# A change to a kernel

A Trainium2 kernel in raw Bass. Each change is traced through the code before it is run; then its result is given, and at the end why.

## The inputs

From the reference program:

~~~python
D_MODEL = 1024
BATCH = 1
SEQ = 256
DEPTH = 1
N_BRANCH = 4
BRANCH_W = D_MODEL // 4
HEAD_DIM = 64
POOL_WINDOWS = (2, 4, 8, 16)
POOL_GROUP = BRANCH_W // len(POOL_WINDOWS)
FOX_HEADS = BRANCH_W // HEAD_DIM
DSA_HEADS = BRANCH_W // HEAD_DIM
IDX_HEADS = 4
IDX_DIM = 64
DSA_TOPK = 256
CONV_W = 31
CONV_CH = BRANCH_W
N_GROUPS = 4
EXPERTS_PER_GROUP = 4
N_EXPERTS = N_GROUPS * EXPERTS_PER_GROUP
TOP_K_INNER = 2
D_FF_EXPERT = D_MODEL // 2
Q_BLOCK = 128
LN_EPS = 1e-5
NEG_INF = -1e30
DEEPNORM_ALPHA = (2.0 * DEPTH) ** 0.25
DEEPNORM_BETA = (8.0 * DEPTH) ** -0.25
SPLIT_SIZES = (
    BRANCH_W,
    FOX_HEADS * HEAD_DIM,
    FOX_HEADS * HEAD_DIM,
    FOX_HEADS * HEAD_DIM,
    FOX_HEADS,
    DSA_HEADS * HEAD_DIM,
    HEAD_DIM,
    HEAD_DIM,
    IDX_HEADS * IDX_DIM,
    IDX_DIM,
    IDX_HEADS,
    2 * CONV_CH,
    N_BRANCH * D_MODEL,
)
P_TOTAL = sum(SPLIT_SIZES)
kernel_name = "hybrid_pool_fox_dsa_conv_hmoe_deepnorm"
def setup_inputs(seed: int = 0) -> dict:
    key = jax.random.key(seed)
    ks = jax.random.split(key, 32)
    L, D = DEPTH, D_MODEL
    f32 = jnp.float32
    nrm = lambda k, shape, s: (jax.random.normal(k, shape, f32) * s)
    return {
        "x": nrm(ks[0], (BATCH, SEQ, D), 1.0),
        "ln_in_g": 1.0 + nrm(ks[1], (D,), 0.05),
        "ln_in_b": nrm(ks[2], (D,), 0.05),
        "w_in": nrm(ks[3], (L, D, P_TOTAL), D ** -0.5),
        "b_forget": 3.0 + nrm(ks[4], (L, FOX_HEADS), 0.5),
        "b_gate": nrm(ks[5], (L, N_BRANCH * D), 0.1),
        "pool_w": nrm(ks[6], (L, len(POOL_WINDOWS), POOL_GROUP, POOL_GROUP), POOL_GROUP ** -0.5),
        "pool_scale": 1.0 + nrm(ks[7], (L, BRANCH_W), 0.1),
        "conv_dw": nrm(ks[8], (L, CONV_W, CONV_CH), CONV_W ** -0.5),
        "conv_b": nrm(ks[9], (L, CONV_CH), 0.02),
        "conv_ln_g": 1.0 + nrm(ks[10], (L, CONV_CH), 0.05),
        "conv_ln_b": nrm(ks[11], (L, CONV_CH), 0.05),
        "w_branch": nrm(ks[12], (L, N_BRANCH, BRANCH_W, D), BRANCH_W ** -0.5),
        "w_out": nrm(ks[13], (L, D, D), D ** -0.5 * DEEPNORM_BETA),
        "ln1_g": 1.0 + nrm(ks[14], (L, D), 0.05),
        "ln1_b": nrm(ks[15], (L, D), 0.05),
        "router_g": nrm(ks[16], (L, D, N_GROUPS), D ** -0.5),
        "router_g_b": nrm(ks[17], (L, N_GROUPS), 0.01),
        "router_e": nrm(ks[18], (L, D, N_EXPERTS), D ** -0.5),
        "router_e_b": nrm(ks[19], (L, N_EXPERTS), 0.01),
        "expert_w_gate": nrm(ks[20], (L, N_EXPERTS, D, D_FF_EXPERT), D ** -0.5),
        "expert_w_up": nrm(ks[21], (L, N_EXPERTS, D, D_FF_EXPERT), D ** -0.5),
        "expert_w_down": nrm(ks[22], (L, N_EXPERTS, D_FF_EXPERT, D), D_FF_EXPERT ** -0.5 * DEEPNORM_BETA),
        "ln2_g": 1.0 + nrm(ks[23], (L, D), 0.05),
        "ln2_b": nrm(ks[24], (L, D), 0.05),
    }
def setup_inputs(seed=0):
    import zlib
    import numpy as np
    out = dict(_drawn_inputs(seed))
    spreads = {}
    factors = {'b_forget': 37.096,
     'b_gate': 3.403,
     'conv_b': 5.38,
     'conv_ln_g': 3.383,
     'conv_ln_b': 5.323,
     'router_g_b': 24.32,
     'router_e_b': 24.201}
    for name, (base, spread) in spreads.items():
        noise = np.random.default_rng([zlib.crc32(name.encode()), seed]).standard_normal(out[name].shape)
        drawn = base * np.exp(spread * noise) if base else spread * noise
        out[name] = __import__('jax').numpy.asarray(drawn.astype(out[name].dtype))
    for name, factor in factors.items():
        out[name] = (out[name] * factor).astype(out[name].dtype)
    return out
~~~

## The kernel

This version passes the check below. Parts that the changes do not touch are left out, as marked.

~~~python
import concourse.bass as bass
from concourse import mybir
from contextlib import ExitStack
def hybrid_trunk_kernel(nc: bass.Bass, a: dict, out: bass.AP):
    F32 = mybir.dt.float32
    I32 = mybir.dt.int32
    ALU = mybir.AluOpType
    ACT = mybir.ActivationFunctionType
    AX = mybir.AxisListType
    P = 128
    T, D = a["x"].shape[1], a["x"].shape[2]
    TB = T // P
    KC = D // P
    HALF = 512
    BW = D // 4
# ... lines 16 to 19 left out
    PADP = 16
    NB = 4
    NG = a["router_g"].shape[2]
    NE = a["router_e"].shape[2]
    EPG = NE // NG
# ... lines 25 to 30 stand in the diff
    TOPK = min(256, T // 4)
    ROUNDS = TOPK // 8
    NEG = -1e30
    TAKEN = -3e38
    EPS = 1e-5
    ALPHA = 2.0 ** 0.25
# ... lines 37 to 39 left out
    sizes = dict(pool=BW, fq=BW, fk=BW, fv=BW, ff=NH, dq=BW, dk=DH, dv=DH, iq=BW, ik=DH, iw=NH,
                 conv=2 * BW, gate=NB * D)
# ... lines 42 to 69 left out
    with ctx:
        def sb(name, shape, dt=F32):
            return ctx.enter_context(nc.sbuf_tensor(name, shape, dt))
        def sem(name):
            return ctx.enter_context(nc.semaphore(name))
        SLOTS = 6
        RING = 8
        with ExitStack() as rooms:
            rounded = [rooms.enter_context(nc.sbuf_tensor(f"rounded{i}", [P, KC * HALF], mybir.dt.float32r))
# ... lines 79 to 83 left out
        place = {0: 0, 1: KC * HALF, 2: 0, 3: 0}
        def early(part, shape, rows=P):
            n = 1
            for d in shape:
                n *= d
            at = place[part]
            place[part] += n
            assert place[part] <= (1 if part == 0 else 2) * KC * HALF
            v = (xflat if part == 3 else gflat)[0:rows, at:at + n]
            if len(shape) == 2:
                v = v.rearrange("p (a b) -> p a b", b=shape[1])
            if len(shape) == 3:
                v = v.rearrange("p (a b c) -> p a b c", b=shape[1], c=shape[2])
            return v
        hT = sb("hT", [P, KC, T])
        lnp = sb("lnp", [P, 2, D])
        hn = sb("hn", [P, TB, D])
        work = sb("work", [P, TB, D])
# ... lines 102 to 104 left out
        ident = sb("ident", [P, P])
        tri = sb("tri", [P, 3 * P])
        ln1p = sb("ln1p", [P, 2, D])
# ... lines 108 to 112 left out
        slot_no = sb("slot_no", [P, CAP])
# ... lines 114 to 129 left out
        glu = early(3, [2, T])
        hpad = early(3, [2, PADC + T])
        convy = early(3, [2, T])
        brT = early(3, [NB, 2, T])
        fs = sb("fs", [P, 6, TB, NH])
        lsb = early(0, [TB, NH, P])
        cq = sb("cq", [P, TB, NH])
        fbias0 = early(1, [NH, P])
        fbias1 = early(1, [NH, T])
        rel = early(0, [NH, T])
        score = [sb(f"score{b}", [P, (b + 1) * P]) for b in range(TB)]
        top8 = sb("top8", [P, 8])
        logit = [lflat[:, 2 * T:D].rearrange("p (h k) -> p h k", h=NH), early(3, [NH, T])]
        alibi = lflat[:, D:2 * D].rearrange("p (h k) -> p h k", h=NH)
        probT = early(3, [2, NH * P])
        tmp = probT
        smx = sb("smx", [P, 2, TB, 3, NH])
        stats = sb("stats", [P, TB, 2, 6])
# ... lines 148 to 166 stand in the diff
        bank = ctx.enter_context(nc.psum_tensor("bank", [P, 8, HALF], F32))
        def pair_bank(i):
            return bank[:, i:i + 2, :].rearrange("p a (j k) -> p (a j) k", j=2)
        s_x = [sem(f"x_loaded{t}") for t in range(TB)]
        s_vin = sem("ln_in_rows_loaded")
# ... lines 172 to 174 left out
        s_slot = [sem(f"slot{i}_loaded") for i in range(RING)]
        s_lnp = sem("ln_params_loaded")
# ... lines 177 to 235 left out
        s_mix = sem("branch_merged")
# ... lines 237 to 244 left out
        s_h1 = sem("layer1_output_ready")
        s_rtT = sem("router_logits_by_channel_in_psum")
        s_rtTo = sem("router_logits_by_channel_out")
        s_rt = sem("router_logits_in_psum")
        s_re = sem("router_exp_argument")
        s_rex = sem("router_exp_done")
        s_mask = sem("expert_mask_ready")
        s_rank = sem("ranks_in_psum")
# ... lines 253 to 264 stand in the diff
        m_u = sem("expert_up_in_psum")
        m_silu = sem("expert_silu_done")
        m_h = sem("expert_hidden_ready")
        m_hT = sem("expert_hidden_turned")
        m_hTo = sem("expert_hidden_turned_out")
        m_cT = sem("combine_turned")
# ... lines 271 to 281 stand in the diff
        s_shift = sem("last_mean_over_std_ready")
        s_zlast = sem("last_half_block_normalised")
        s_fin = sem("output_rows_ready")
        s_fin2 = sem("last_half_block_ready")
        s_out = sem("output_stored")
# ... lines 287 to 291 left out
        FIRST = [0] * RING
# ... lines 293 to 298 left out
        def slot(name, cols=HALF):
# ... lines 300 to 337 left out
        def _(sp):
            for t in range(TB):
                sp.dma_start(work[:, t, :], x_v[:, t, :]).then_inc(s_x[t], 16)
# ... lines 341 to 356 left out
            def load_bgate(t):
# ... lines 358 to 361 left out
                sp.dma_start(bgate[:, t % 2, :],
                             a["b_gate"][0][c:c + HALF].partition_broadcast(P)).then_inc(s_bg[t % 2], 16)
            for t in range(8):
# ... lines 365 to 367 left out
                sp.dma_start(slot(f"g{t}"), w_in[:, :, c:c + HALF]).then_inc(s_slot[SLOT[f"g{t}"]], 16)
# ... lines 369 to 382 left out
            sp.wait_ge(s_mix, 4 * NB)
            for e in range(RING - SLOTS):
# ... lines 385 to 391 left out
            def load_pairs(body, half, first):
                for n in range(first, BODY * 6):
                    pair, part = divmod(n, 6)
                    before, bpart = divmod(n - RING + BODY * 6, 6)
                    sp.wait_ge(PART_USED[bpart], body * BODY + before - BODY + 1)
                    load_part(sp, n % RING, half * BODY + pair, part)
            load_pairs(0, 0, RING)
            load_pairs(1, 1, 0)
            sp.wait_ge(s_np, 1)
            npass = sp.value_load(npass_i[0:1, 0:1], min_val=1, max_val=PASSES)
            with sp.If(npass > 1):
                with sp.Fori(1, npass) as again:
# ... lines 404 to 411 stand in the diff
            sp.dma_start(out_v[:, 1, 0:HALF], work[:, 1, 0:HALF]).then_inc(s_out, 16)
            sp.wait_ge(s_fin2, 1)
            sp.dma_start(out_v[:, 1, HALF:D], work[:, 1, HALF:D]).then_inc(s_out, 16)
            sp.wait_ge(s_out, 16 * 3)
        @block.gpsimd
        def _(pool):
            n = [0]
            def link(ins):
                n[0] += 1
                ins.then_inc(s_pch, 1)
                pool.wait_ge(s_pch, n[0])
            link(pool.memset(ident[:, :], 0.0))
            pool.affine_select(out=ident[:, :], in_=ident[:, :], compare_op=ALU.not_equal, fill=1.0, base=0,
# ... lines 425 to 444 left out
            def affine(t, dst, lnp, done):
                link(pool.tensor_tensor(dst[:, t, :], work[:, t, :], lnp[:, 0, :], ALU.mult))
                pool.tensor_tensor(dst[:, t, :], dst[:, t, :], lnp[:, 1, :], ALU.add).then_inc(done, 1)
# ... lines 448 to 450 left out
            pool.dma_start(rbias[:, 0:NG], a["router_g_b"][0].partition_broadcast(P)).then_inc(s_small, 16)
            pool.dma_start(rbias[:, NG:NG + NE], a["router_e_b"][0].partition_broadcast(P)).then_inc(s_small, 16)
# ... lines 453 to 455 left out
            pool.wait_ge(s_lnp, 32)
# ... lines 457 to 464 left out
            for name in ("s_val", "s_conv"):
                for q in range(4):
                    c = slice(q * QUARTER, (q + 1) * QUARTER)
                    pool.wait_ge(s_whi[name], q + 1)
                    pool.tensor_tensor(rounded[SLOT[name]][:, c], ring[:, SLOT[name], c],
                                       rounded[ROUNDED_AT[name]][:, c], ALU.subtract).then_inc(s_wlo[name], 1)
            def tile_rest(t):
                for q in range(4):
                    c = slice(q * QUARTER, (q + 1) * QUARTER)
                    pool.wait_ge(s_hi, 4 * t + q + 1)
                    pool.tensor_tensor(rounded[SLOT[f"g{t}"]][:, c], ring[:, SLOT[f"g{t}"], c],
                                       rounded[tile_part(t, 0)][:, c], ALU.subtract).then_inc(s_lo[1], 1)
            def gate_bias(t):
                dq, nb = divmod(t, NB)
                pool.wait_ge(s_bg[t % 2], 16 * (t // 2 + 1))
                pool.wait_ge(s_gout, 2 * (t + 1))
                g = gates[:, dq, :].rearrange("p (t n c) -> p t n c", t=TB, n=NB)[:, :, nb, :]
                pool.tensor_tensor(g, g, bgate[:, t % 2, :].unsqueeze(1).broadcast_to([P, TB, HALF]),
                                   ALU.add).then_inc(s_gbias, 1)
# ... lines 484 to 487 left out
            for q in range(4):
                c = slice(q * QUARTER, (q + 1) * QUARTER)
                pool.wait_ge(s_wbhi, q + 1)
                pool.tensor_tensor(rounded[SLOT["wb1"]][:, c], ring[:, SLOT["wb1"], c],
                                   rounded[WB_PART[1][0]][:, c], ALU.subtract).then_inc(s_wblo[1], 1)
            for j in range(2):
                for q in range(4):
                    c = slice(q * QUARTER, (q + 1) * QUARTER)
# ... lines 496 to 510 stand in the diff
            def root(t):
                nln[0] += 1
                act.wait_ge(s_var, nln[0])
                act.activation(mv[:, t, 3:4], mv[:, t, 2:3], ACT.Sqrt).then_inc(s_std, 1)
            def turned_rows(t, turned, bk, gain, bias, done, k0=0):
# ... lines 516 to 525 left out
            act.dma_start(bforget[:, :], a["b_forget"][0].partition_broadcast(P)).then_inc(s_bf, 16)
            act.dma_start(lnp[:, 0, :], a["ln_in_g"].partition_broadcast(P)).then_inc(s_lnp, 16)
            act.dma_start(lnp[:, 1, :], a["ln_in_b"].partition_broadcast(P)).then_inc(s_lnp, 16)
# ... lines 529 to 544 left out
            act.activation(iqT[:, :, :], u, ACT.Copy).then_inc(s_uout["iq"], 1)
# ... lines 546 to 552 left out
            act.activation(hT_part[0], hT[:, :, :], ACT.Copy).then_inc(s_hThi, 1)
# ... lines 554 to 563 left out
            act.activation(misc[:, :, :], u[:, :, 0:DH + 2 * NH], ACT.Copy).then_inc(s_uout["misc"], 1)
# ... lines 565 to 568 left out
            act.activation(dqT[:, :, :], u, ACT.Copy, scale=SCALE).then_inc(s_uout["dq"], 1)
# ... lines 570 to 584 left out
            act.activation(fqT[:, :, :], u, ACT.Copy, scale=SCALE).then_inc(s_uout["fq"], 1)
            u = unit("fk")
            act.activation(fkT[:, :, :], u, ACT.Copy).then_inc(s_uout["fk"], 1)
            unit_rounded("s_conv", 6)
            u = unit("fv")
            act.activation(fv[:, :, :], u, ACT.Copy).then_inc(s_uout["fv"], 1)
# ... lines 591 to 600 left out
            def turned(kc):
# ... lines 602 to 607 left out
                act.activation(probT[:, kc, :], bank[:, 6, :], ACT.Copy).then_inc(s_pTo, 1)
            def branch(i):
                act.wait_ge(s_pv, 2 * (i + 1))
                act.activation(brT[:, 1 + i], bank[:, 7, :].rearrange("p (j t) -> p j t", j=2),
                               ACT.Copy).then_inc(s_att, 1)
            def gate_out(t, b):
# ... lines 614 to 616 left out
                act.activation(g[:, b, nb, :], bank[:, b, :], ACT.Copy).then_inc(s_gout, 1)
# ... lines 618 to 620 left out
            act.activation(poolv[:, :, PADP:PADP + T], u, ACT.Copy).then_inc(s_uout["pool"], 1)
# ... lines 622 to 676 left out
            act.dma_start(ln1p[:, 0, :], a["ln1_g"][0].partition_broadcast(P)).then_inc(s_lnp, 16)
            act.dma_start(ln1p[:, 1, :], a["ln1_b"][0].partition_broadcast(P)).then_inc(s_lnp, 16)
# ... lines 679 to 693 left out
            def merged_rounded(i):
                act.wait_ge(s_mT, i + 1)
                act.activation(merged_part[0][:, 2 * i:2 * i + 2, :],
                               bank[:, 4 + i % 2, :].rearrange("p (c t) -> p c t", c=2), ACT.Copy)\
                    .then_inc(s_mTo, 1)
            def w_out_rounded(j, quarters):
                loaded(act, f"wo{j}")
                for q in quarters:
                    c = slice(q * QUARTER, (q + 1) * QUARTER)
                    act.activation(rounded[WO_PART[j][0]][:, c], ring[:, SLOT[f"wo{j}"], c], ACT.Copy)\
                        .then_inc(s_wohi, 1)
            act.wait_ge(s_up, 2 * NB)
# ... lines 706 to 708 left out
            act.wait_ge(s_up, 4 * NB)
            w_out_rounded(1, range(0, 2))
            merged_rounded(2)
            w_out_rounded(1, range(2, 4))
            merged_rounded(3)
            root(0)
            turned_rows(0, s_zT, 4, "ln1_g", "ln1_b", s_h1Ta)
# ... lines 716 to 736 stand in the diff
            act.activation(work[:, 1, HALF:D], acc[:, 1, HALF:D], ACT.Identity, bias=mv[:, 1, 5:6],
                           scale=mv[:, 1, 4:5]).then_inc(s_zlast, 1)
        @block.tensor
        def _(pe):
            def stay_warm(bk, n):
                for _ in range(n):
                    pe.transpose(bank[:, bk, 0:P], ident[:, :], ident[:, :])
# ... lines 744 to 746 left out
            pe.transpose(bank[:, 4, 0:NIN], vrows[0:NIN, :], ident[0:NIN, 0:NIN]).then_inc(s_vT, 1)
            def turn_rows(ready, bk, done):
                for t in range(TB):
                    pe.wait_ge(ready, t + 1)
                    for k in range(KC):
                        c = k % (KC // 2)
                        last = pe.transpose(bank[:, bk + 2 * t + k // (KC // 2), c * P:(c + 1) * P],
                                            work[:, t, k * P:(k + 1) * P], ident[:, :])
# ... lines 755 to 835 left out
            pe.transpose(bank[:, 7, 0:NROW], vrows[:, :], ident[0:NROW, 0:NROW]).then_inc(s_vT, 1)
# ... lines 837 to 958 left out
            def turn_merged(i):
                pe.wait_ge(s_mix, 8 * (i // 2 + 1))
# ... lines 961 to 970 left out
            def out_part(j, t, k0, k1):
                if k0 == 0:
                    pe.wait_ge(s_mix, 13 + 2 * t + j)
# ... lines 974 to 985 left out
            for dq in range(2):
                w = [rounded_slot(i) for i in WB_PART[dq]]
                for t in range(TB):
                    for n in range(NB):
                        if i < 2:
                            pe.wait_ge(s_gout, 16)
                        if t == 0:
                            pe.wait_ge(s_wblo[dq], n + 1)
                            pe.wait_ge(s_brlo, NB if n == 3 else NB - 1)
                        if i >= 4:
                            pe.wait_ge(s_mix, i - 3)
# ... lines 997 to 1016 left out
            for t in range(TB):
# ... lines 1018 to 1020 left out
                for k in range(KC):
                    last = pe.matmul(bank[0:NG + NE, t, 0:P], rw[:, k, :], hT[:, k, t * P:(t + 1) * P],
                                     start=(k == 0), stop=(k == KC - 1))
                last.then_inc(s_rtT, 1)
            for t in range(TB):
                pe.wait_ge(s_rtTo, t + 1)
                last = pe.transpose(bank[:, 2, t * 32:t * 32 + NG + NE], lgT[0:NG + NE, t * P:(t + 1) * P],
                                    ident[0:NG + NE, 0:NG + NE])
# ... lines 1029 to 1031 left out
            mask = rt[:, 12, :, :]
            o = bank[:, 1, 0:TB * NE]
            pe.matmul(o[:, 0:TB * NE], tri[:, P:2 * P], mask.rearrange("p t e -> p (t e)"),
                      start=True, stop=False)
            pe.matmul(o[:, NE:2 * NE], tri[:, 2 * P:3 * P], mask[:, 0, :], start=False, stop=True)\
                .then_inc(s_rank, 1)
# ... lines 1038 to 1116 stand in the diff
            def chain(ins):
                n[0] += 1
                ins.then_inc(s_dch, 1)
                return n[0]
            def link(ins):
                dve.wait_ge(s_dch, chain(ins))
            nln = [0]
            def half_stats(t, src, i):
                link(dve.bn_stats(stats[:, t, i, :], src))
            def row_var(t, parts):
                link(dve.bn_aggr(mv[:, t, 0:2], stats[:, t, 0:parts, :]))
                dve.tensor_scalar(mv[:, t, 2:3], mv[:, t, 1:2], EPS, None, ALU.add).then_inc(s_var, 1)
            def row_stats(t, src, width):
                parts = (width + HALF - 1) // HALF
                for i in range(parts):
                    w = width // parts
                    last = dve.bn_stats(stats[:, t, i, :], src[:, i * w:(i + 1) * w])
                link(last)
                row_var(t, parts)
# ... lines 1136 to 1144 left out
            for t in range(TB):
                inverse_std(t)
                normalise(t, work[:, t, :], work[:, t, :]).then_inc(s_z, 1)
# ... lines 1148 to 1162 left out
            dve.tensor_tensor(hT_part[1], hT[:, :, :], hT_part[0], ALU.subtract).then_inc(s_hTlo, 1)
# ... lines 1164 to 1176 left out
            dve.tensor_scalar(fs[:, 3], fs[:, 2], 1.0, None, ALU.add).then_inc(s_ls, 1)
# ... lines 1178 to 1199 left out
            def tile_rest(t):
                for q in range(4):
                    c = slice(q * QUARTER, (q + 1) * QUARTER)
                    dve.wait_ge(s_hi, 4 * t + q + 1)
                    dve.tensor_tensor(rounded[SLOT[f"g{t}"]][:, c], ring[:, SLOT[f"g{t}"], c],
                                      rounded[tile_part(t, 0)][:, c], ALU.subtract).then_inc(s_lo[0], 1)
# ... lines 1206 to 1208 left out
            dve.scalar_tensor_tensor(out=fs[:, 5], in0=fs[:, 0], scalar=0.0, in1=fs[:, 4],
                                     op0=ALU.min, op1=ALU.subtract).then_inc(s_lsb, 1)
# ... lines 1211 to 1223 left out
            dve.scalar_tensor_tensor(out=fbias1[:, :, :], in0=pair_bank(0), scalar=-1.0,
                                     in1=causal[:, :].unsqueeze(1).broadcast_to([P, NH, T]),
                                     op0=ALU.mult, op1=ALU.add).then_inc(s_cumo, 1)
# ... lines 1227 to 1287 left out
            dve.tensor_tensor(hpad[:, :, PADC:PADC + T], bank[:, 3, :].rearrange("p (c t) -> p c t", c=2),
                              glu[:, :, :], ALU.mult).then_inc(s_uout["conva"], 1)
# ... lines 1290 to 1337 left out
            for q in range(4):
                c = slice(q * QUARTER, (q + 1) * QUARTER)
                link(dve.tensor_copy(rounded[WB_PART[0][0]][:, c], ring[:, SLOT["wb0"], c]))
                dve.tensor_tensor(rounded[SLOT["wb0"]][:, c], ring[:, SLOT["wb0"], c],
                                  rounded[WB_PART[0][0]][:, c], ALU.subtract).then_inc(s_wblo[0], 1)
            dve.wait_ge(s_cbr, 1)
            split_branch(3)
            def merged_rest(i):
                dve.wait_ge(s_mTo, i + 1)
                c = slice(2 * i, 2 * i + 2)
                dve.tensor_tensor(merged_part[1][:, c, :],
                                  bank[:, 4 + i % 2, :].rearrange("p (c t) -> p c t", c=2),
                                  merged_part[0][:, c, :], ALU.subtract).then_inc(s_mTlo, 1)
            i = 0
            for dq in range(2):
                g = gates[:, dq, :].rearrange("p (t n c) -> p t n c", t=TB, n=NB)
                for t in range(TB):
# ... lines 1355 to 1357 left out
                    for nb in range(NB):
# ... lines 1359 to 1362 left out
                        if nb:
                            link(ins)
                            dve.tensor_tensor(o, o, tmp[:, nb % 2, :], ALU.add).then_inc(s_mix, 1)
                        else:
                            ins.then_inc(s_mix, 1)
                        i += 1
                        dve.wait_ge(s_mix, i)
# ... lines 1370 to 1381 left out
            for t in range(TB):
# ... lines 1383 to 1386 left out
                normalise(t, work[:, t, :], work[:, t, :]).then_inc(s_z1, 1)
            turned_rows(1, s_zT, 4, "ln1_g", "ln1_b", s_h1Td)
            for t in range(TB):
                dve.wait_ge(s_rtT, t + 1)
                dve.tensor_copy(lgT[0:NG + NE, t * P:(t + 1) * P], bank[0:NG + NE, t, 0:P]).then_inc(s_rtTo, 1)
            dve.wait_ge(s_rt, 1)
            R = [rt[:, i] for i in range(16)]
# ... lines 1394 to 1399 left out
            def first_max(v, val, hot, s):
# ... lines 1401 to 1404 left out
                link(dve.tensor_tensor(hot, s, rv[:, 2, :].unsqueeze(2).broadcast_to([P, rows, EPG]),
# ... lines 1406 to 1412 left out
            link(dve.scalar_tensor_tensor(out=v2, in0=hot1, scalar=TAKEN, in1=v1, op0=ALU.mult, op1=ALU.add))
            first_max(v2, rv[:, 1, :], hot2, s4)
            hotg4 = hot1.rearrange("p (t r) j -> p t r j", t=TB)[:, :, 0, :].unsqueeze(3)\
                .broadcast_to([P, TB, NG, EPG])
            link(dve.tensor_tensor(chosen, hot1, hot2, ALU.add))
            dve.tensor_tensor(R[12].rearrange("p t (g j) -> p t g j", g=NG), hotg4, by_group(chosen),
                              ALU.mult).then_inc(s_mask, 1)
            top = rv[:, :, :].rearrange("p i (t r) -> p i t r", t=TB)
            link(dve.tensor_tensor(R[7][:, :, 0:NG], lg[:, :, 0:NG],
                                   top[:, 0, :, 0:1].broadcast_to([P, TB, NG]), ALU.subtract))
            dve.tensor_tensor(R[7][:, :, NG:NG + NR], top[:, 1], top[:, 0], ALU.subtract).then_inc(s_re, 1)
# ... lines 1424 to 1440 stand in the diff
            dispatch(0)
            dve.wait_ge(s_rex, 1)
            e2 = R[8][:, :, NG + 1:NG + NR]
            link(dve.tensor_reduce(R[10][:, :, 0], R[8][:, :, 0:NG], AX.X, ALU.add))
            link(dve.tensor_scalar(R[10][:, :, 1:NR], e2, 1.0, None, ALU.add))
            link(dve.reciprocal(R[10][:, :, 0:NR], R[10][:, :, 0:NR]))
            link(dve.tensor_tensor(R[9][:, :, 0:NG], R[10][:, :, 1:NR],
                                   R[10][:, :, 0:1].broadcast_to([P, TB, NG]), ALU.mult))
            link(dve.tensor_tensor(R[9][:, :, NG:2 * NG], R[9][:, :, 0:NG], e2, ALU.mult))
            for hot, c in ((hot1, 0), (hot2, NG)):
                link(dve.tensor_tensor(by_group(hot), by_group(hot), R[9][:, :, c:c + NG].unsqueeze(3)
                                       .broadcast_to([P, TB, NG, EPG]), ALU.mult))
            link(dve.tensor_tensor(by_group(hot1), by_group(hot1), by_group(hot2), ALU.add))
            link(dve.tensor_tensor(R[13].rearrange("p t (g j) -> p t g j", g=NG), hotg4, by_group(hot1),
                                   ALU.mult))
            dve.memset(npass_f[:, 0:1], 1.0)
            dve.wait_ge(s_tot, 1)
            link(dve.tensor_reduce(npass_f[:, 6:7], bank[:, 7, 0:NE], AX.X, ALU.max))
            for q in range(1, PASSES):
                last = dve.tensor_scalar(npass_f[:, q:q + 1], npass_f[:, 6:7], CAP * q + 0.5, None, ALU.is_gt)
# ... lines 1461 to 1467 stand in the diff
                for t in range(TB):
# ... lines 1469 to 1528 stand in the diff
                .then_inc(s_shift, 1)
            scaled(0, slice(0, D))
            scaled(1, slice(0, HALF))
_INS = ["x", "ln_in_g", "ln_in_b", "w_in", "b_forget", "b_gate", "pool_w", "pool_scale", "conv_dw", "conv_b",
        "conv_ln_g", "conv_ln_b", "w_branch", "w_out", "ln1_g", "ln1_b", "router_g", "router_g_b",
        "router_e", "router_e_b", "expert_w_gate", "expert_w_up", "expert_w_down", "ln2_g", "ln2_b"]
# ... lines 1535 to 1551 left out
~~~

## The check

Each version is built for the chip and then run in the instruction-level simulator with its race detector on. The run must end, and the outputs must be finite and agree with the reference within bounds. A version can fail by a data race, a semaphore race, a deadlock, NaN or inf, wrong values, a read of memory that it has not written, or a refusal by the build. The simulator fills memory that was never written with NaN and refuses most reads of bytes that still belong to an earlier tile. The race detector takes semaphore waits and drains, with what follows from them, as order. Queue order serves between TensorE's matmuls and transposes, except in the row-tile case below; on another engine it does not order a compute instruction's write after an earlier compute instruction's read, whatever the distance. It also counts as data races, when nothing orders them, two engines on one PSUM bank and 32-partition quadrant, reads included; two matmuls from different row tiles of one tiling mode into one bank and quadrant; and two Pool instructions in which different Q7 cores both read or both write the same 16 partitions, the cores being counted from each operand's start partition. A wait on an engine's compute instruction covers its earlier compute instructions. Most reads of SBUF or PSUM bytes last written under another tensor's name are refused, padding included.

## Change 1, to the kernel above

~~~diff
--- before.py
+++ after.py
@@ -25,6 +25,7 @@
     DFF = a["expert_w_gate"].shape[3]
     FC = DFF // P
     PAIRS = NE // 2
+    GROUPS = NE // 4
     BODY = 4
     CAP = 64
     PASSES = T // CAP
@@ -148,19 +149,30 @@
         mv = sb("mv", [P, TB, 6])
         lgT = early(2, [T])
         lg = early(2, [TB, NG + NE])
-        xg = early(2, [KC, P])
+        xg = early(2, [KC, 2 * P])
         rt = early(2, [16, TB, NE])
         rq = early(2, [5, TB * (NG + NE)])
         rv = early(2, [3, TB * (NG + 1)])
-        rankp = early(2, [PASSES * PAIRS + 1, TB, 2])
-        wpair = early(2, [PASSES * PAIRS, TB, 2])
-        disp = early(2, [TB, 2, CAP])
-        dispw = early(2, [TB, 2, CAP])
-        comb = early(2, [TB * P])
+        rankp = early(2, [PASSES * GROUPS + 1, TB, 4])
+        wpair = early(2, [PASSES * PAIRS + 1, TB, 2])
+        wcur = early(2, [TB, 2])
+        wslot = early(2, [1])
         silu_g = early(2, [DFF])
+        assert place[2] <= KC * HALF
+        moe_r = rounded[RING + 1]
+        moe_at = [0]
+        def moe_rounded(n):
+            moe_at[0] += n
+            return moe_r[:, moe_at[0] - n:moe_at[0]]
+        disp = moe_rounded(TB * 4 * CAP).rearrange("p (t e s) -> p t e s", t=TB, e=4)
+        comb = moe_rounded(2 * TB * P).rearrange("p (i n) -> p i n", i=2)
+        yhi = moe_rounded(D)
+        ylo = moe_rounded(D)
+        place[2] = KC * HALF + moe_at[0]
         hexp = early(2, [DFF])
         hexT = early(2, [FC * P])
-        yexp = early(2, [D])
+        h1lo = rounded[RING + 2][:, 0:TB * D].rearrange("p (t n) -> p t n", t=TB)
+        h1hi = rounded[RING + 2][:, TB * D:2 * TB * D].rearrange("p (t n) -> p t n", t=TB)
         npass_f = sb("npass_f", [P, 8])
         npass_i = sb("npass_i", [P, 1], I32)
         acc = hn
@@ -253,12 +265,14 @@
         s_tot = sem("expert_totals_in_psum")
         s_tab = sem("tables_ready")
         s_np = sem("passes_known")
+        s_h1hi = sem("layer1_output_rounded")
+        s_h1lo = sem("layer1_output_rest_rounded")
+        m_zero = sem("first_merge_operands_cleared")
         m_disp = sem("dispatch_ready")
-        m_dispw = sem("weighted_dispatch_ready")
+        m_wcur = sem("pair_weights_copied")
         m_xg = sem("tokens_gathered")
         m_xga = sem("gathered_out_by_scalar")
         m_xgd = sem("gathered_out_by_vector")
-        m_xg0 = sem("tokens_gathered_first_chunks")
         m_g0 = sem("expert_gate_first_chunks_used")
         m_g = sem("expert_gate_in_psum")
         m_u0 = sem("expert_up_first_chunks_used")
@@ -271,11 +285,10 @@
         m_cTo = sem("combine_turned_out")
         m_y0 = sem("expert_output_first_half_in_psum")
         m_y = sem("expert_output_in_psum")
-        m_ya = sem("expert_output_out_by_scalar")
-        m_yd = sem("expert_output_out_by_vector")
+        m_yhi = sem("expert_output_rounded")
+        m_ylo = sem("expert_output_rest_rounded")
         m_c = sem("combined_in_psum")
         m_acc = sem("residual_sum_begun_or_added_to")
-        m_stat = sem("first_half_statistics_or_residual_begun")
         s_dch = sem("vector_chain")
         s_pch = sem("gpsimd_chain")
         s_ach = sem("scalar_chain")
@@ -404,8 +417,8 @@
                     for half in range(2):
                         load_pairs(sp.snap(again * 2 + half), half, 0)
             sp.wait_ge(s_h1, TB)
-            sp.dma_start(lnp[:, 0, :], a["ln2_g"][0].partition_broadcast(P)).then_inc(s_lnp, 16)
-            sp.dma_start(lnp[:, 1, :], a["ln2_b"][0].partition_broadcast(P)).then_inc(s_lnp, 16)
+            sp.dma_start(ln1p[:, 0, :], a["ln2_g"][0].partition_broadcast(P)).then_inc(s_lnp, 16)
+            sp.dma_start(ln1p[:, 1, :], a["ln2_b"][0].partition_broadcast(P)).then_inc(s_lnp, 16)
             sp.wait_ge(s_fin, 1)
             sp.dma_start(out_v[:, 0, :], work[:, 0, :]).then_inc(s_out, 16)
             sp.wait_ge(s_fin, 2)
@@ -496,15 +509,22 @@
                     pool.wait_ge(s_wohi, 4 * j + q + 1)
                     pool.tensor_tensor(rounded[SLOT[f"wo{j}"]][:, c], ring[:, SLOT[f"wo{j}"], c],
                                        rounded[WO_PART[j][0]][:, c], ALU.subtract).then_inc(s_wolo, 1)
+            pool.wait_ge(s_mix, 4 * NB)
+            pool.memset(comb[:, :, :].bitcast(F32), 0.0).then_inc(m_zero, 1)
+            pool.memset(moe_r[:, moe_at[0] - 2 * D:moe_at[0]].bitcast(F32), 0.0).then_inc(m_ylo, 1)
             pool.wait_ge(s_lnp, 64)
             for t in range(TB):
                 pool.wait_ge(s_zT, t + 1)
                 affine(t, work, ln1p, s_h1)
+            for t in range(TB):
+                pool.wait_ge(s_h1hi, t + 1)
+                pool.wait_ge(s_rtT, TB)
+                pool.tensor_tensor(h1lo[:, t, :], work[:, t, :], h1hi[:, t, :], ALU.subtract).then_inc(s_h1lo, 1)
             pool.wait_ge(s_lnp, 96)
             pool.wait_ge(s_zlast, 1)
             o = work[:, 1, HALF:D]
-            link(pool.tensor_tensor(o, o, lnp[:, 0, HALF:D], ALU.mult))
-            pool.tensor_tensor(o, o, lnp[:, 1, HALF:D], ALU.add).then_inc(s_fin2, 1)
+            link(pool.tensor_tensor(o, o, ln1p[:, 0, HALF:D], ALU.mult))
+            pool.tensor_tensor(o, o, ln1p[:, 1, HALF:D], ALU.add).then_inc(s_fin2, 1)
         @block.scalar
         def _(act):
             nln = [0]
@@ -716,21 +736,37 @@
             root(1)
             turned_rows(0, s_zT, 4, "ln1_g", "ln1_b", s_h1Ta, KC // 2)
             turned_rows(1, s_zT, 4, "ln1_g", "ln1_b", s_h1Ta)
+            for t in range(TB):
+                act.wait_ge(s_h1, t + 1)
+                act.activation(h1hi[:, t, :], work[:, t, :], ACT.Copy).then_inc(s_h1hi, 1)
             act.wait_ge(s_re, 1)
             act.activation(rt[:, 8, :, 0:2 * NG + 1], rt[:, 7, :, 0:2 * NG + 1], ACT.Exp).then_inc(s_rex, 1)
+            def gathered(b):
+                act.activation(xg[:, 2 * b:2 * b + 2, :].rearrange("p k s -> p (k s)"), bank[:, 2, :], ACT.Copy)\
+                    .then_inc(m_xga, 1)
+            for b in (0, 2):
+                act.wait_ge(m_xg, b + 1)
+                gathered(b)
             act.wait_ge(s_np, 1)
             npass = act.value_load(npass_i[0:1, 0:1], min_val=1, max_val=PASSES)
-            act.wait_ge(m_xg0, 1)
-            act.activation(xg[:, 0:KC // 2, :].rearrange("p k s -> p (k s)"), bank[:, 2, :], ACT.Copy)\
-                .then_inc(m_xga, 1)
-            with act.Fori(0, act.snap(npass * PAIRS)) as it:
-                act.wait_ge(m_g, it + 1)
-                act.activation(silu_g[:, :], bank[:, 0, :], ACT.Silu).then_inc(m_silu, 1)
-                act.wait_ge(m_xg0, it + 2)
-                act.activation(xg[:, 0:KC // 2, :].rearrange("p k s -> p (k s)"), bank[:, 2, :], ACT.Copy)\
-                    .then_inc(m_xga, 1)
-                act.wait_ge(m_y, it + 1)
-                act.activation(yexp[:, HALF:D], bank[:, 6, :], ACT.Copy).then_inc(m_ya, 1)
+            with act.Fori(0, act.snap(npass * (PAIRS // BODY))) as body:
+                for j in range(BODY):
+                    it = body * BODY + j
+                    group = body * (BODY // 2) + j // 2
+                    act.wait_ge(m_g, it + 1)
+                    act.activation(silu_g[:, :], bank[:, 0, :], ACT.Silu).then_inc(m_silu, 1)
+                    act.wait_ge(m_hT, it + 1)
+                    act.activation(hexT[:, :], bank[:, 4, :], ACT.Copy).then_inc(m_hTo, 1)
+                    if j % 2:
+                        act.wait_ge(m_xg, group * 4 + 5)
+                        gathered(0)
+                    act.wait_ge(m_y0, it + 1)
+                    act.activation(yhi[:, 0:HALF], bank[:, 5, :], ACT.Copy).then_inc(m_yhi, 1)
+                    if j % 2:
+                        act.wait_ge(m_xg, group * 4 + 7)
+                        gathered(2)
+                    act.wait_ge(m_y, it + 1)
+                    act.activation(yhi[:, HALF:D], bank[:, 6, :], ACT.Copy).then_inc(m_yhi, 1)
             root(0)
             root(1)
             act.wait_ge(s_shift, 1)
@@ -1038,79 +1074,101 @@
             pe.matmul(bank[:, 7, 0:NE], tri[:, 2 * P:3 * P], mask[:, 0, :], start=True, stop=False)
             pe.matmul(bank[:, 7, 0:NE], tri[:, 2 * P:3 * P], mask[:, 1, :], start=False, stop=True)\
                 .then_inc(s_tot, 1)
-            def gather(chunks):
-                for k in chunks:
+            def gather(b):
+                for k in (2 * b, 2 * b + 1):
                     for t in range(TB):
-                        last = pe.matmul(bank[:, 2 + k // 4, (k % 4) * P:(k % 4 + 1) * P],
-                                         work[:, t, k * P:(k + 1) * P],
-                                         disp[:, t].rearrange("p e s -> p (e s)"),
-                                         start=(t == 0), stop=(t == TB - 1))
-                    if k == KC // 2 - 1:
-                        last.then_inc(m_xg0, 1)
-                    if k == KC - 1:
-                        last.then_inc(m_xg, 1)
+                        for part in (h1hi, h1lo):
+                            last = pe.matmul(bank[:, 2 + b % 2, (k % 2) * 2 * P:(k % 2 + 1) * 2 * P],
+                                             part[:, t, k * P:(k + 1) * P],
+                                             disp[:, t].rearrange("p e s -> p (e s)"),
+                                             start=(t == 0 and part is h1hi), stop=(t == TB - 1 and part is h1lo))
+                last.then_inc(m_xg, 1)
+            MERGED_IN = (5, 0, 6, 7)
+            def merge(before, half):
+                for t in range(TB):
+                    for part in (yhi, ylo):
+                        last = pe.matmul(bank[:, MERGED_IN[2 * half + t], :], comb[:, before % 2, t * P:(t + 1) * P],
+                                         part[:, half * HALF:(half + 1) * HALF], start=(part is yhi),
+                                         stop=(part is ylo))
+                    last.then_inc(m_c, 1)
             pe.wait_ge(m_disp, 1)
-            pe.wait_ge(s_h1, TB)
-            gather(range(KC))
+            pe.wait_ge(s_h1hi, TB)
+            pe.wait_ge(s_h1lo, TB)
+            gather(0)
+            gather(1)
+            pe.wait_ge(m_xga, 1)
+            gather(2)
+            pe.wait_ge(m_xgd, 1)
+            gather(3)
+            pe.wait_ge(m_zero, 1)
+            pe.wait_ge(m_ylo, 1)
             pe.wait_ge(s_np, 1)
             npass = pe.value_load(npass_i[0:1, 0:1], min_val=1, max_val=PASSES)
             with pe.Fori(0, pe.snap(npass * (PAIRS // BODY))) as body:
                 for j in range(BODY):
                     it = body * BODY + j
+                    group = body * (BODY // 2) + j // 2
                     def weights(part):
                         load = 6 * j + part
                         s = load % RING
                         each = BODY * 6 // RING
                         pe.wait_ge(s_slot[s], body * (32 * each) + FIRST[s] + 32 * (load // RING + 1))
                         return expert_slot(s)
-                    pe.wait_ge(m_xga, it + 1)
+                    own = disp[:, :, 2 * (j % 2):2 * (j % 2) + 2, :].bitcast(F32)
+                    pe.wait_ge(m_acc, it * 4 + 2)
+                    pe.wait_ge(m_wcur, it + 1)
+                    for t in range(TB):
+                        pe.transpose(bank[:, 7, t * P:(t + 1) * P], own[:, t].rearrange("p e s -> p (e s)"),
+                                     ident[:, :])
+                    for t in range(TB):
+                        last = pe.matmul(bank[:, 7, TB * P:TB * P + 2], own[:, t].rearrange("p e s -> p (e s)"),
+                                         wcur[:, t, :], start=(t == 0), stop=(t == TB - 1))
+                    last.then_inc(m_cT, 1)
                     for part in range(4):
-                        if part == 1:
-                            pe.wait_ge(m_xgd, it + 1)
+                        if part < 2:
+                            pe.wait_ge(m_xga, group * 2 + 1 + part)
+                            pe.wait_ge(m_xgd, group * 2 + 1 + part)
                         h = part % 2
                         w = weights(part)
                         for k in range(FC):
                             for e in range(2):
+                                c = P * (j % 2) + CAP * e
                                 last = pe.matmul(bank[CAP * e:CAP * e + CAP, part // 2, :],
-                                                 xg[:, FC * h + k, CAP * e:CAP * e + CAP], w[:, e, k, :],
+                                                 xg[:, FC * h + k, c:c + CAP], w[:, e, k, :],
                                                  start=(h == 0 and k == 0), stop=(h == 1 and k == FC - 1))
                         last.then_inc(PART_USED[part], 1)
-                    pe.wait_ge(m_dispw, it + 1)
-                    pe.wait_ge(m_acc, it * 4 + 1)
-                    for t in range(TB):
-                        last = pe.transpose(bank[:, 7, t * P:(t + 1) * P],
-                                            dispw[:, t].rearrange("p e s -> p (e s)"), ident[:, :])
-                    last.then_inc(m_cT, 1)
-                    pe.wait_ge(m_disp, it + 2)
-                    gather(range(0, 2))
+                    pe.wait_ge(m_silu, it + 1)
+                    pe.wait_ge(m_cTo, it + 1)
+                    for half in range(2):
+                        pe.wait_ge(m_ylo, it * 2 + half)
+                        merge(j + 1, half)
                     pe.wait_ge(m_h, it + 1)
                     for f in range(FC):
                         last = pe.transpose(bank[:, 4, f * P:(f + 1) * P], hexp[:, f * P:(f + 1) * P],
                                             ident[:, :])
                     last.then_inc(m_hT, 1)
-                    gather(range(2, 4))
+                    if j % 2:
+                        pe.wait_ge(m_disp, group + 2)
+                        gather(0)
+                        gather(1)
                     pe.wait_ge(m_hTo, it + 1)
                     for half in range(2):
                         w = weights(4 + half)
+                        pe.wait_ge(m_acc, it * 4 + 3 + 2 * half)
                         for f in range(FC):
                             for e in range(2):
                                 last = pe.matmul(bank[CAP * e:CAP * e + CAP, 5 + half, :],
                                                  hexT[:, f * P + CAP * e:f * P + CAP * e + CAP],
                                                  w[:, e, f, :], start=(f == 0), stop=(f == FC - 1))
                         last.then_inc(PART_USED[4 + half], 1)
-                        gather(range(4 + 2 * half, 6 + 2 * half))
-                        if half == 0:
-                            pe.wait_ge(m_cTo, it + 1)
-                            pe.wait_ge(m_yd, it + 1)
-                        else:
-                            pe.wait_ge(m_ya, it + 1)
-                        for t in range(TB):
-                            i = 2 * half + t
-                            if i >= 2:
-                                pe.wait_ge(m_acc, it * 4 + i)
-                            pe.matmul(bank[:, 7 if i % 2 == 0 else 4, :], comb[:, t * P:(t + 1) * P],
-                                      yexp[:, half * HALF:(half + 1) * HALF], start=True, stop=True)\
-                                .then_inc(m_c, 1)
+                        if j % 2:
+                            pe.wait_ge((m_xga, m_xgd)[half], group * 2 + 3)
+                            gather(2 + half)
+            pairs = pe.snap(npass * PAIRS)
+            pe.wait_ge(m_acc, pairs * 4 + 2)
+            for half in range(2):
+                pe.wait_ge(m_ylo, pairs * 2 + half)
+                merge(BODY + 1, half)
         @block.vector
         def _(dve):
             n = [0]
@@ -1424,17 +1482,20 @@
             dve.wait_ge(s_rank, 1)
             ranks = bank[:, 1, 0:2 * NE].rearrange("p (t e) -> p t e", t=TB)
             link(dve.tensor_tensor(R[14], ranks, R[12], ALU.mult))
-            slots = slot_no[:, :].unsqueeze(1).broadcast_to([P, 2, CAP])
-            def dispatch(it):
+            slots = slot_no[:, :].unsqueeze(1).broadcast_to([P, 4, CAP])
+            def dispatch(group):
                 for t in range(TB):
-                    r = rankp[:, bass.ds(it, 1), t, :].rearrange("p o e -> p (o e)")
-                    last = dve.tensor_tensor(disp[:, t], slots, r.unsqueeze(2).broadcast_to([P, 2, CAP]),
+                    r = rankp[:, bass.ds(group, 1), t, :].rearrange("p o e -> p (o e)")
+                    last = dve.tensor_tensor(disp[:, t], slots, r.unsqueeze(2).broadcast_to([P, 4, CAP]),
                                              ALU.is_equal)
                 last.then_inc(m_disp, 1)
+            def pair_weights(it):
+                dve.tensor_copy(wcur[:, :, :], wpair[:, bass.ds(it, 1), :, :].rearrange("p o t e -> p (o t) e"))\
+                    .then_inc(m_wcur, 1)
             def pass_ranks(q):
                 for t in range(TB):
-                    last = dve.tensor_scalar(rankp[:, q * PAIRS:(q + 1) * PAIRS, t, :],
-                                             R[14][:, t].rearrange("p (i e) -> p i e", e=2),
+                    last = dve.tensor_scalar(rankp[:, q * GROUPS:(q + 1) * GROUPS, t, :],
+                                             R[14][:, t].rearrange("p (i e) -> p i e", e=4),
                                              -1.0 - CAP * q, None, ALU.add)
                 return last
             link(pass_ranks(0))
@@ -1461,7 +1522,8 @@
             link(last)
             link(dve.tensor_reduce(npass_f[:, PASSES:PASSES + 1], npass_f[:, 0:PASSES], AX.X, ALU.add))
             dve.tensor_copy(npass_i[:, :], npass_f[:, PASSES:PASSES + 1]).then_inc(s_np, 1)
-            dve.memset(rankp[:, PASSES * PAIRS], -1.0)
+            dve.memset(rankp[:, PASSES * GROUPS], -1.0)
+            dve.memset(wpair[:, PASSES * PAIRS], 0.0)
             for q in range(PASSES):
                 if q:
                     pass_ranks(q)
@@ -1469,60 +1531,72 @@
                     last = dve.tensor_copy(wpair[:, q * PAIRS:(q + 1) * PAIRS, t, :],
                                            R[13][:, t].rearrange("p (i e) -> p i e", e=2))
             link(last)
+            def gathered(b):
+                dve.tensor_copy(xg[:, 2 * b:2 * b + 2, :].rearrange("p k s -> p (k s)"), bank[:, 3, :])\
+                    .then_inc(m_xgd, 1)
+            pair_weights(0)
+            for b in (1, 3):
+                dve.wait_ge(m_xg, b + 1)
+                gathered(b)
             dve.wait_ge(s_h1, TB)
             for t in range(TB):
-                dve.tensor_scalar(acc[:, t, :], work[:, t, :], ALPHA, None, ALU.mult)\
-                    .then_inc((m_stat, m_acc)[t], 1)
-            def gathered():
-                dve.tensor_copy(xg[:, KC // 2:KC, :].rearrange("p k s -> p (k s)"), bank[:, 3, :])\
-                    .then_inc(m_xgd, 1)
-            dve.wait_ge(m_xg, 1)
-            gathered()
+                dve.tensor_scalar(acc[:, t, :], work[:, t, :], ALPHA, None, ALU.mult).then_inc(m_acc, 1)
+            def merged(i):
+                half, t = divmod(i, 2)
+                o = acc[:, t, half * HALF:(half + 1) * HALF]
+                return dve.tensor_tensor(o, o, bank[:, (5, 0, 6, 7)[i], :], ALU.add)
             dve.wait_ge(s_np, 1)
             npass = dve.value_load(npass_i[0:1, 0:1], min_val=1, max_val=PASSES)
-            with dve.Fori(0, dve.snap(npass * PAIRS)) as it:
-                dve.wait_ge(m_disp, it + 1)
-                for t in range(TB):
-                    w = wpair[:, bass.ds(it, 1), t, :].rearrange("p o e -> p (o e)")
-                    last = dve.tensor_tensor(dispw[:, t], disp[:, t],
-                                             w.unsqueeze(2).broadcast_to([P, 2, CAP]), ALU.mult)
-                last.then_inc(m_dispw, 1)
-                dve.wait_ge(m_dispw, it + 1)
-                dve.wait_ge(m_xg, it + 1)
-                dispatch(it + 1)
-                dve.wait_ge(m_u, it + 1)
-                dve.wait_ge(m_silu, it + 1)
-                dve.tensor_tensor(hexp[:, :], silu_g[:, :], bank[:, 1, :], ALU.mult).then_inc(m_h, 1)
-                dve.wait_ge(m_cT, it + 1)
-                dve.tensor_copy(comb[:, :], bank[:, 7, 0:TB * P]).then_inc(m_cTo, 1)
-                dve.wait_ge(m_hT, it + 1)
-                dve.tensor_copy(hexT[:, :], bank[:, 4, :]).then_inc(m_hTo, 1)
-                dve.wait_ge(m_y0, it + 1)
-                dve.tensor_copy(yexp[:, 0:HALF], bank[:, 5, :]).then_inc(m_yd, 1)
-                dve.wait_ge(m_acc, it * 4 + 1)
-                for i in range(4):
-                    half, t = divmod(i, 2)
-                    if i == 2:
-                        dve.wait_ge(m_xg, it + 2)
-                        gathered()
-                    dve.wait_ge(m_c, it * 4 + i + 1)
-                    o = acc[:, t, half * HALF:(half + 1) * HALF]
-                    dve.tensor_tensor(o, o, bank[:, 7 if i % 2 == 0 else 4, :], ALU.add).then_inc(m_acc, 1)
-                    if half == 0:
-                        dve.wait_ge(m_acc, it * 4 + i + 2)
-                        dve.wait_ge(m_stat, it * 2 + i + 1)
-                        dve.bn_stats(stats[:, t, 0, :], o).then_inc(m_stat, 1)
-            dve.wait_ge(m_acc, dve.snap(npass * (4 * PAIRS) + 1))
+            with dve.Fori(0, dve.snap(npass * (PAIRS // BODY))) as body:
+                for j in range(BODY):
+                    it = body * BODY + j
+                    group = body * (BODY // 2) + j // 2
+                    dve.wait_ge(m_cT, it + 1)
+                    dve.tensor_copy(comb[:, j % 2, :], bank[:, 7, 0:TB * P])
+                    dve.tensor_copy(wslot[0:CAP, :], bank[0:CAP, 7, TB * P:TB * P + 1])
+                    dve.tensor_copy(wslot[CAP:P, :], bank[CAP:P, 7, TB * P + 1:TB * P + 2]).then_inc(m_cTo, 1)
+                    if j % 2:
+                        dispatch(group + 1)
+                    dve.wait_ge(m_cTo, it + 1)
+                    dve.wait_ge(m_u, it + 1)
+                    dve.wait_ge(m_silu, it + 1)
+                    dve.scalar_tensor_tensor(out=hexp[:, :], in0=silu_g[:, :], scalar=wslot[:, 0:1],
+                                             in1=bank[:, 1, :], op0=ALU.mult, op1=ALU.mult).then_inc(m_h, 1)
+                    dve.wait_ge(m_acc, it * 4 + 2)
+                    for i in range(4):
+                        dve.wait_ge(m_c, it * 4 + i + 1)
+                        merged(i).then_inc(m_acc, 1)
+                    dve.wait_ge(m_wcur, it + 1)
+                    if j % 2:
+                        dve.wait_ge(m_xg, group * 4 + 6)
+                        gathered(1)
+                    if j < BODY - 1:
+                        pair_weights(it + 1)
+                    for half in range(2):
+                        dve.wait_ge(m_yhi, it * 2 + half + 1)
+                        c = slice(half * HALF, (half + 1) * HALF)
+                        dve.tensor_tensor(ylo[:, c], bank[:, 5 + half, :], yhi[:, c], ALU.subtract)\
+                            .then_inc(m_ylo, 1)
+                    if j % 2:
+                        dve.wait_ge(m_xg, group * 4 + 8)
+                        gathered(3)
+                    if j == BODY - 1:
+                        pair_weights(it + 1)
+            pairs = dve.snap(npass * PAIRS)
+            dve.wait_ge(m_acc, pairs * 4 + 2)
             dve.wait_ge(s_lnp, 96)
-            dve.wait_ge(m_stat, dve.snap(npass * (2 * PAIRS) + 1))
-            for t in range(TB):
-                half_stats(t, acc[:, t, HALF:D], 1)
-                row_var(t, 2)
+            for i in range(4):
+                half, t = divmod(i, 2)
+                dve.wait_ge(m_c, pairs * 4 + i + 1)
+                link(merged(i))
+                half_stats(t, acc[:, t, half * HALF:(half + 1) * HALF], half)
+                if half:
+                    row_var(t, 2)
             def scaled(t, c):
                 link(dve.scalar_tensor_tensor(out=work[:, t, c], in0=acc[:, t, c], scalar=mv[:, t, 0:1],
-                                              in1=lnp[:, 0, c], op0=ALU.subtract, op1=ALU.mult))
+                                              in1=ln1p[:, 0, c], op0=ALU.subtract, op1=ALU.mult))
                 dve.scalar_tensor_tensor(out=work[:, t, c], in0=work[:, t, c], scalar=mv[:, t, 4:5],
-                                         in1=lnp[:, 1, c], op0=ALU.mult, op1=ALU.add).then_inc(s_fin, 1)
+                                         in1=ln1p[:, 1, c], op0=ALU.mult, op1=ALU.add).then_inc(s_fin, 1)
             inverse_std(0)
             inverse_std(1)
             dve.tensor_scalar(mv[:, 1, 5:6], mv[:, 1, 0:1], mv[:, 1, 4:5], -1.0, ALU.mult, ALU.mult)\
~~~

### Trace

1. Hunks in order.
 - `GROUPS = NE // 4` is 4.
 - The buffer hunk widens `xg` to [8,256] and reshapes `rankp` and `wpair`. It adds `wcur` and `wslot`, and puts `disp`, `comb`, `yhi`, `ylo` in `rounded[RING + 1]` and `h1lo`, `h1hi` in `rounded[RING + 2]`.
 - Semaphores: adds `s_h1hi`, `s_h1lo`, `m_zero`, `m_wcur`, `m_yhi`, `m_ylo`; drops `m_dispw`, `m_xg0`, `m_ya`, `m_yd`, `m_stat`.
 - SP: ln2 rows go to `ln1p`.
 - Pool: two memsets, `h1lo`, and ln2 read from `ln1p`.
 - Scalar: `h1hi`, gathers from bank 2, silu from bank 0, `hexT` from bank 4, `yhi` from banks 5 and 6.
 - Tensor: gathers in banks 2 and 3, merges in banks 5, 0, 6, 7, one iteration late.
 - Vector: dispatch by four experts, `wcur`, `wslot`, merges, `ylo`, final statistics.

2. Does the space assert hold? With PASSES=4, PAIRS=8, NG+NE=20, the sum is 256 + 40 + 2048 + 512 + 200 + 30 + 17·8=136 + 33·4=132 + 4 + 1 + 512 = 3871, under 4096. `moe_at` is 512+512+1024+1024 = 3072, so `place[2]` becomes 7168. `hexp` and `hexT` bring it to 8192, exactly the bound `2 * KC * HALF`. It holds.

3. Are the rounded rooms free and present? Their allocation, and the homes of `merged_part` and `WO_PART`, are left out. The printed lines show the memsets behind `pool.wait_ge(s_mix, 4 * NB)`, reached when the sixteenth gate product has been added. ACT writes `h1hi` after `turned_rows(1, s_zT, ...)`, hence behind the layer-1 transposes. `h1lo` additionally waits `s_rtT`. Nothing printed contradicts them.

4. Can a name mismatch refuse a read? `own` is `disp...bitcast(F32)`, the same tensor as the write. `yhi` and `ylo` are written and read through `moe_r`; `wcur`, `wslot`, `hexp` stay under the flat tensor. `wslot[0:CAP]` and `wslot[CAP:P]` together cover all 128 partitions before `scalar=wslot[:, 0:1]`, with `dve.wait_ge(m_cTo, it + 1)` between. Every new name has a writer first.

5. ln2 in `ln1p`: who still reads ln1? `affine(t, work, ln1p, s_h1)` does, and SP waits `s_h1 >= TB`. Both consumers wait `s_lnp >= 96`, that is six loads of 16. Closed by those waits.

6. Initial gathers. PE waits `m_disp 1`, `s_h1hi 2`, `s_h1lo 2`. gather(0) to bank 2, gather(1) to bank 3; gather(2) waits `m_xga 1`, gather(3) waits `m_xgd 1`. Counts end at `m_xg`=4, `m_xga`=2, `m_xgd`=2. ACT issues `h1hi` before Exp, and the vector's `s_re` does not need it, so no cycle. The two chunks in one bank are sequential groups, so the later start clears only bits of a finished sum.

7. Iteration it=0. `m_acc`=2 from the two ALPHA products, `m_wcur`=1. Transposes fill bank 7 columns 0:256, and the weight product fills 256:258. Does its start spoil the transposes? The Trainium skill's PSUM page says a first matmul clears `has_written` bits over the bank, not data; nothing accumulates on the transposed columns. Good.
 Merge uses `comb[:, 1]`, `yhi`, `ylo`, all cleared by Pool and gated by `m_zero 1` and `m_ylo 1`. It adds zero.

8. Middle trip, it=5 (body 1, j=1, group 2). Start: `m_acc >= 22` means the merges of it 0..4 are read, freeing banks 0 and 7. Gate parts wait `m_xga` and `m_xgd` at 5 then 6; two initial plus two for each of groups 0 and 1 gives 6. Part 0 uses chunks 0..3 (b=0 and 1), part 1 uses chunks 4..7. Right.
 merge half 0 waits `m_ylo >= 10`: 1 + 2·4 + 1 = 10, the first half of it=4. Half 1 waits 11. Bank 0 is behind `m_silu 6`, bank 7 behind `m_cTo 6`, banks 5 and 6 behind the `ylo` reads, which themselves wait for `yhi`.
 The y product to bank 5 waits `m_acc >= 23` (merge 0 read); to bank 6 waits 25 (merge 2 read). Each bank is free.

9. Does the odd iteration deadlock? PE after `m_hT` waits `m_disp >= 4`; the vector issues `dispatch(3)` right after the comb copies, before it waits for the hidden product. PE then runs gathers 0 and 1 and waits `m_hTo`, already served by ACT. ACT gathers bank 2 at `m_xg` 13, PE issues y0, then gather(2) behind `m_xga 7`. The vector finishes four merges, gathers bank 3 at 14, subtracts `ylo` half 0 after `m_y0`, half 1 after `m_y`, then gathers at 16. PE needs `m_xgd 7` for gather(3), from the earlier vector gather. Each wait is met by an earlier instruction.

10. Same-engine hazards on the vector. Is `wslot` overwritten while `hexp` still reads it? The next write waits `m_cT`, PE had waited `m_acc it*4+2`, and those merges follow the `hexp` operation. `disp` is rewritten after `m_cT`, which covers PE's reads. `wcur` is rewritten after `m_cT` and `m_wcur it+1`. `comb[j%2]` was last read by the previous iteration's merge, covered by the four `m_c` waits. `xg` is rewritten only after `m_xg`, later on PE than the gate products. Scalar `yhi` writes follow `m_y0` or `m_y`, after the merges on PE. All are ordered.

11. Could two increments meet one wait on `m_ylo`? Pool gives 1; the vector adds only after PE passed `m_ylo 1`. No.

12. Values. Slot rows 0:64 take weight column 0, rows 64:128 column 1, matching `wcur[:, t, e]`. The factor enters `hexp` linearly, so an unweighted `comb` scatters correctly. hi plus lo preserves precision, one-hot operands are exact. Pair columns `P * (j % 2) + CAP * e` match the four-expert order. Extra reads `rankp[16]` (-1) and `wpair[32]` (0) are in bounds and set.

13. Last trip and tail. With `pairs`, PE waits `m_acc pairs*4+2` and `m_ylo` 2·pairs, 2·pairs+1; `merge(BODY + 1)` takes comb[1], the buffer of j=3. The vector waits `m_c` up to pairs·4+4, links each merge before `bn_stats`, and `row_var` follows the second half. Sound.

14. Operand legality: `scalar_tensor_tensor` takes one PSUM tensor, Pool touches only SBUF, and merges stay at 512 columns.

15. Weighing: no fault was followed to failure. The riskiest access is the reuse of bank 5 by merge, then by y, then by merge; `m_ylo` and `pe.wait_ge(m_acc, it * 4 + 3 + 2 * half)` close it. Residual doubt lies in the unprinted room layout. The forecast is a pass.

Verdict before the run: it passes the check (chance of passing: 79 in 100).

### Result

The version passed the check. It also gave the right result on a Trainium2 chip.

## Why change 1 passed

A near version failed with a data race:

~~~text
PsumBankConflict: PSUM bank conflict (core 0): Activation READ(bank) and the earlier PE WRITE(bank) both use PSUM bank 6, partitions 0-31, and nothing orders them: the earlier instruction is PE instruction #1847 and engine Activation is only synchronized with PE instructions through #1835.
Prior Instruction I-2953 :  PE Matmult out=[dt.float32@bank_set+3072:[[4096, 128], [1, 512]]] in=[dt.float32r@rounded9_set+2048:[[4096, 128], [1, 512]], dt.float32r@rounded9_set+896:[[4096, 128], [1, 128]]] start_tensor_calc=False stop_tensor_calc=True tile_size=(128, 128) tile_position=(0, 0)  update:S[combined_in_psum]++1
[cut]
~~~

From that version to this one:

~~~diff
--- before.py
+++ after.py
@@ -1084,5 +1084,5 @@
                                              start=(t == 0 and part is h1hi), stop=(t == TB - 1 and part is h1lo))
                 last.then_inc(m_xg, 1)
-            MERGED_IN = (5, 6, 0, 7)
+            MERGED_IN = (5, 0, 6, 7)
             def merge(before, half):
                 for t in range(TB):
@@ -1155,5 +1155,5 @@
                     for half in range(2):
                         w = weights(4 + half)
-                        pe.wait_ge(m_acc, it * 4 + 3 + half)
+                        pe.wait_ge(m_acc, it * 4 + 3 + 2 * half)
                         for f in range(FC):
                             for e in range(2):
@@ -1545,5 +1545,5 @@
                 half, t = divmod(i, 2)
                 o = acc[:, t, half * HALF:(half + 1) * HALF]
-                return dve.tensor_tensor(o, o, bank[:, (5, 6, 0, 7)[i], :], ALU.add)
+                return dve.tensor_tensor(o, o, bank[:, (5, 0, 6, 7)[i], :], ALU.add)
             dve.wait_ge(s_np, 1)
             npass = dve.value_load(npass_i[0:1, 0:1], min_val=1, max_val=PASSES)
~~~

The easiest break is the merge after the loop, where bank 6 is reused. ACT reads bank 6 for `yhi[:, HALF:D]`. Half 1 of `ylo` waits for that read and reads bank 6 itself. With `MERGED_IN = (5, 0, 6, 7)`, bank 6 is written only in half 1, behind `pe.wait_ge(m_ylo, pairs * 2 + half)`, value 2·pairs+1.

The near version had `(5, 6, 0, 7)`, so half 0 wrote bank 6 at 2·pairs, which covers only the first half of `ylo`. The message's operands decode to `comb[:, 1]` with t=1, `ylo` half 0 and bank 6. Likely this is the merge after the loop. From #1835, taken as the last output product, eight matmuls of `gather(3)` and four merge matmuls reach #1847 exactly.

Inside the loop both orders are safe: `pe.wait_ge(m_silu, it + 1)` covers ACT's earlier bank 6 read and `m_cTo` covers the vector's. After the loop no such wait precedes the merge. `3 + 2 * half` goes with the new order: the second output product needs merge 2 out of bank 6.

The deciding rule, no two engines unordered on one bank and quadrant, comes from the check, the message and the Trainium skill's PSUM page.

The trace in hindsight. The forecast was right. Step 8 decided it with "banks 5 and 6 behind the `ylo` reads" and the recounted values 10, 11, 23 and 25. Step 13 gave the right final counts but never tied 2·pairs+1 to ACT's bank 6 read, the place where the near version failed; step 15 put the main risk on bank 5. Step 3 rested on left-out lines for the layout of the rounded rooms; the passing run settles that doubt and the space total of step 2.

To carry over. When a merge is deferred past a loop, check each bank it writes after the last trip against the other engine's last read: waits such as `m_silu` that cover it inside the loop are absent there.
